# A change to a kernel

A Trainium2 kernel in raw Bass. Each change is traced through the code before it is run; then its result is given, and at the end why.

## The inputs

From the reference program:

~~~python
D_MODEL = 1024
BATCH = 1
SEQ = 512
DEPTH = 1
D_MIX = D_MODEL
ATT_HEADS = 8
ATT_KV_HEADS = 2
ATT_HEAD_DIM = 64
ATT_GROUP = ATT_HEADS // ATT_KV_HEADS
WINDOW = 128
ATT_BLOCK = WINDOW
ROPE_THETA = 10000.0
MLSTM_HEADS = 4
MLSTM_V_DIM = D_MIX // 2 // MLSTM_HEADS
MLSTM_QK_DIM = MLSTM_V_DIM // 2
MLSTM_CHUNK = 64
CONV_WIDTH = 4
F_BIAS_LO = 3.0
F_BIAS_HI = 6.0
PEER_HEADS = 8
PEER_KEYS = 128
PEER_EXPERTS = PEER_KEYS * PEER_KEYS
PEER_QUERY_DIM = 256
PEER_HALF = PEER_QUERY_DIM // 2
PEER_TOPK = 16
PEER_BLOCK = 64
N_MOD = 6
NORM_EPS = 1e-6
ATT_WIDTH = ATT_HEADS * ATT_HEAD_DIM
ATT_KV_WIDTH = ATT_KV_HEADS * ATT_HEAD_DIM
MLSTM_QK_WIDTH = MLSTM_HEADS * MLSTM_QK_DIM
MLSTM_WIDTH = MLSTM_HEADS * MLSTM_V_DIM
IN_SIZES = (ATT_WIDTH, ATT_KV_WIDTH, ATT_KV_WIDTH, MLSTM_QK_WIDTH, MLSTM_QK_WIDTH, MLSTM_WIDTH, MLSTM_HEADS, MLSTM_HEADS, MLSTM_WIDTH)
IN_SPLITS = tuple(int(s) for s in np.cumsum(IN_SIZES)[:-1])
D_IN = int(sum(IN_SIZES))
~~~

The reference program's inputs, by name, type and shape:

~~~text
x: float32 [1, 512, 1024]
c: float32 [1, 1024]
positions: int32 [1, 512]
w_mod: float32 [1, 1024, 6144]
b_mod: float32 [1, 6144]
g_pre_mix: float32 [1, 1024]
g_post_mix: float32 [1, 1024]
w_in: float32 [1, 1024, 2312]
conv_w: float32 [1, 4, 512]
b_igate: float32 [1, 4]
b_fgate: float32 [1, 4]
mlstm_norm_g: float32 [1, 4, 128]
att_sinks: float32 [1, 8]
w_out: float32 [1, 1024, 1024]
g_pre_ffn: float32 [1, 1024]
g_post_ffn: float32 [1, 1024]
peer_wq: float32 [1, 1024, 2048]
peer_keys1: float32 [1, 8, 128, 128]
peer_keys2: float32 [1, 8, 128, 128]
peer_u: float32 [1, 16384, 1024]
peer_v: float32 [1, 16384, 1024]
~~~

## The kernel

This version passes the check below. Parts that the changes do not touch are left out, as marked.

~~~python
from contextlib import ExitStack
import concourse.bass as bass
from concourse import mybir
F32 = mybir.dt.float32
F32R = mybir.dt.float32r
I32 = mybir.dt.int32
U32 = mybir.dt.uint32
ALU = mybir.AluOpType
ACT = mybir.ActivationFunctionType
AX = mybir.AxisListType.X
P = 128
T = 512
NT = T // P
D = 1024
DC = D // P
HEADS, KV, DH = 8, 2, 64
GROUP = HEADS // KV
MH, MV, MQ = 4, 128, 64
TAPS = 4
NEG = -1.0e30
EPS = 1e-6
PI = 3.141592653589793
TWO_PI_HI, TWO_PI_MID = 6.28125, 0.0019350051879882812
TWO_PI_LO = 2 * PI - TWO_PI_HI - TWO_PI_MID
ROUND = 12582912.0
C_AQ, C_AK, C_MQ, C_MV, C_MI, C_MF, C_MO, C_END = 0, 512, 768, 1280, 1792, 1796, 1800, 2312
SHIFT1, SCALE1, GATE1, SHIFT2, SCALE2, GATE2 = range(6)
PH, PK, PTOP = 8, 128, 16
NE = PK * PK
NBLK = NE // P
CAND = [(a, b) for a in range(PTOP) for b in range(PTOP) if (a + 1) * (b + 1) <= PTOP]
NCAND = len(CAND)
K = PH * PTOP
NA, NB = P, 64
T0 = NA + NB
TD = T - T0
KB = K * NB // P
GT = 4
GSTEPS = TD // GT
TB = 20
NTB = TD // TB
BG = 8
NBG = NBLK // BG
NHOT = 4
RING = 4
PE_BLOCK, PE_STEP = 4.8, 0.92
LEAD = 56
SEL_AT = {0: 12, 1: 26, 2: 32, 3: 39}
G_END = LEAD - 6
LESS = 40
DVE_BEHIND = 11.0
ROWS_LEAD, ROWS_TAIL = (14, 20), 68
NF = NBLK - LEAD
END = LEAD + 2 + NBLK
ORDER = list(range(LEAD, NBLK)) + list(range(LEAD))
TILES = [0, 2, 3, 1]
RG = 6
NROWS = 2 * (K + KB)
STEPS_OF = {1: NB // GT, 2: P // GT, 3: P // GT}
EIDX_B_AT = RG
LATE = 2
def tile_of(m):
    return 1 if m < STEPS_OF[1] else 2 if m < STEPS_OF[1] + STEPS_OF[2] else 3
def spread(n, turns):
    at = [i * n // len(turns) for i in range(len(turns) + 1)]
    return {t: at[i + 1] - at[i] for i, t in enumerate(turns)}
def gate_steps():
    steps, m = [[] for _ in range(LEAD)], 0
    ends = {1: SEL_AT[2], 2: SEL_AT[3], 3: G_END}
    for t in (1, 2, 3):
        for it, n in spread(STEPS_OF[t], range(SEL_AT[t] + 1, ends[t] + 1)).items():
            steps[it] = list(range(m, m + n))
            m += n
    return steps
def rows_by_turn():
    n = dict.fromkeys(range(END), 0)
    n |= spread(ROWS_LEAD[0], range(SEL_AT[0] + 2, SEL_AT[3] + 1))
    n |= spread(ROWS_LEAD[1], range(SEL_AT[3] + 1, G_END + 2))
    n |= spread(NROWS - sum(ROWS_LEAD) - ROWS_TAIL, range(LEAD, NBLK))
    n |= spread(ROWS_TAIL, range(NBLK, END - 1))
    return n
STEPS, ROWS_AT = gate_steps(), rows_by_turn()
TURN_OF = [turn for turn in range(END) for _ in range(ROWS_AT[turn])]
class Chain:
    def __init__(self, eng, sem):
        self.eng, self.sem, self.n = eng, sem, 0
    def put(self, ins):
        self.n += 1
        ins.then_inc(self.sem, 1)
    def wait(self):
        self.eng.wait_ge(self.sem, self.n)
    def __call__(self, ins):
        self.put(ins)
        self.wait()
class Banks:
    def __init__(self, psum, order, full, free):
        self.psum, self.full, self.free, self.n = psum, full, free, len(full)
        self.number = {name: i for i, name in enumerate(order)}
        assert len(self.number) == len(order)
    def __call__(self, *name):
        return self.psum[:, self.number[name] % self.n, :]
    def wait_free(self, pe, *name):
        k = self.number[name]
        if k >= self.n:
            pe.wait_ge(self.free[k % self.n], k // self.n)
    def wait_full(self, eng, *name):
        k = self.number[name]
        eng.wait_ge(self.full[k % self.n], k // self.n + 1)
    def wait_released(self, eng, *name):
        k = self.number[name]
        eng.wait_ge(self.free[k % self.n], k // self.n + 1)
    def done(self, ins, *name):
        ins.then_inc(self.full[self.number[name] % self.n], 1)
    def release(self, ins, *name):
        ins.then_inc(self.free[self.number[name] % self.n], 1)
def rsqrt(nc, step, y, a, half_a, t):
    step(nc.vector.tensor_scalar(t.bitcast(U32), a.bitcast(U32), 1, None, ALU.logical_shift_right))
    step(nc.vector.tensor_scalar(y.bitcast(I32), t.bitcast(I32), -1.0, float(0x5F3759DF), ALU.mult, ALU.add))
    step(nc.vector.tensor_scalar(half_a, a, -0.5, None, ALU.mult))
    for _ in range(3):
        step(nc.vector.tensor_tensor(t, y, y, ALU.mult))
        step(nc.vector.tensor_tensor(t, t, half_a, ALU.mult))
        step(nc.vector.scalar_tensor_tensor(out=y, in0=t, scalar=1.5, in1=y, op0=ALU.add, op1=ALU.mult))
def mix_block(nc, A, keep):
    x_sb, hT, ident, cols, gg2 = keep["x"], keep["hT"], keep["ident"], keep["cols"], keep["gg2"]
    with ExitStack() as ctx:
        def sb(name, shape, dt=F32):
            return ctx.enter_context(nc.sbuf_tensor(name, shape, dt))
        def sem(name):
            return ctx.enter_context(nc.semaphore(name))
        mods = [("mod", s, h) for h in range(2) for s in (SCALE1, SHIFT1)]
        mods += [("mod", s, h) for s in (GATE1, SCALE2, SHIFT2, GATE2) for h in range(2)]
        mod_no = {m: i for i, m in enumerate(mods)}
        EARLY, BESIDE = 3, 10
        slabs = mods[0:2] + [("in", C_MQ)] + mods[2:EARLY] + [("in", C_AQ), ("in", C_AK), ("in", C_MV), ("in", C_MO)]
        slabs += mods[BESIDE:] + [("out", h) for h in range(2)]
        NW = 3
# ... lines 138 to 142 left out
        modg = lambda s: [("modg", s, h) for h in range(2)]
        av_of = lambda n: [("av", n, g) for g in range(KV)]
        order = [("rows",)] + [("xT", c) for c in range(DC)]
        order += [("modc", SCALE1, 0), ("modc", SHIFT1, 0)]
        order += [("mq", j) for j in range(4)] + [("modc", SCALE1, 1), ("modc", SHIFT1, 1)]
        order += [(k, t) for k in ("aq", "kv") for t in range(NT)]
        order += modg(GATE1) + [("gi",), ("gf",)] + [("mv", t) for t in range(NT)] + [("modc", SCALE2, h) for h in range(2)]
        order += [("qT", t) for t in range(NT)] + [("kT",), ("gcol",)] + [("rb", h) for h in range(MH)]
        order += scores(0) + mscore(0) + [("modc", SHIFT2, h) for h in range(2)] + [("mo", 0)] + scores(1) + [("mo", 1)]
        order += probsT(0) + av_of(0) + mvalue(0) + mscore(1) + [("mo", 2)]
        order += scores(2) + probsT(1) + av_of(1) + mvalue(1) + mscore(2) + [("mo", 3)]
        order += scores(3) + probsT(2) + av_of(2) + mvalue(2) + mscore(3) + modg(GATE2)
        order += probsT(3) + av_of(3) + mvalue(3)
        out_of = lambda t: [("out", h, t) for h in range(2)]
        h2T_of = lambda t: [("h2T", t, i) for i in range(2)]
        order += out_of(0) + out_of(1) + [("mixT", c) for c in range(4, 8)]
        order += out_of(2) + h2T_of(0) + out_of(3) + h2T_of(1) + h2T_of(2) + h2T_of(3)
        last_use = {("in", C_MQ): ("mq", 3), ("in", C_AQ): ("aq", 3), ("in", C_AK): ("kv", 3),
                    ("in", C_MV): ("mv", 3), ("in", C_MO): ("mo", 3)}
        last_use |= {("out", h): ("out", h, 3) for h in range(2)}
        psum = ctx.enter_context(nc.psum_tensor("mix_psum", [P, 8, 512], F32))
# ... lines 164 to 182 left out
        I_, F_, E_, LF, B_, M_, R_, CS = range(8)
# ... lines 184 to 186 left out
        both = sb("both", [P, NT, D])
# ... lines 188 to 203 left out
        TRI = [0, 4, 7, 9]
# ... lines 205 to 213 left out
        bk = Banks(psum, order, bank_full, bank_free)
# ... lines 215 to 219 left out
        S = {n: sem(n) for n in names}
        block = ctx.enter_context(nc.Block())
        def slab_of(name):
            if name[0] == "mod" and EARLY <= mod_no[name] < BESIDE:
                return x_sb[:].rearrange("p t (i n) -> p (t i) n", i=2)
            return slab[:, slab_no[name] % NW, :, :]
        def wait_slab(pe, name):
            n = slab_no[name]
            pe.wait_ge(slab_in[n % NW], 16 * (n // NW + 1))
        def att_turned(copy, eng, n, g):
            bk.wait_full(eng, "av", n, g)
            src = bk("av", n, g).rearrange("p (c i q) -> p c i q", i=2, q=P)
            for i in range(2):
                rows_ = slice(i * DH, (i + 1) * DH)
                ins = copy(att_T[rows_, 2 * g:2 * g + 2, n * P:(n + 1) * P], src[rows_, :, i, :])
            bk.release(ins, "av", n, g)
        def x_new(t):
            return late[:, t * D:(t + 1) * D]
# ... lines 238 to 266 left out
        def _(pool):
# ... lines 268 to 270 left out
            pool.dma_start(bias_if[:, 1:2], A["b_fgate"].rearrange("a h -> h a"), allow_slow_non_contiguous=True).then_inc(S["small_in"], 16)
            step(nc.gpsimd.memset(ident[:], 0.0))
            nc.gpsimd.affine_select(out=ident[:], in_=ident[:], compare_op=ALU.not_equal, fill=1.0, base=0,
                                    pattern=[[-1, P]], channel_multiplier=1).then_inc(S["consts"], 1)
            nc.gpsimd.memset(conv_in[:, :, 0:3], 0.0).then_inc(S["conv_pad"], 1)
# ... lines 276 to 287 left out
            for name in mods[EARLY:BESIDE]:
                if mod_no[name] > EARLY:
                    pool.wait_ge(S["mods_made"], mod_no[name])
                c0 = name[1] * D + name[2] * 512
                pool.dma_start(slab_of(name), A["w_mod"][0, :, c0:c0 + 512].rearrange("(c p) n -> p c n", p=P)
                               ).then_inc(S["beside_in"], 16)
            for h in range(MH):
                bk.wait_released(pool, "rb", h)
                nc.gpsimd.affine_select(out=r_diag[:, h, :, :], in_=r_all[:, h, :].rearrange("p (b t) -> p b t", b=NT),
                                        compare_op=ALU.is_ge, fill=NEG, base=0, pattern=[[0, NT], [1, P]],
                                        channel_multiplier=-1).then_inc(S["diag_done"], 1)
        CONSTS = 6
        @block.tensor
        def _(pe):
            mm, tr = nc.tensor.matmul, nc.tensor.transpose
            pe.wait_ge(S["consts"], 1)
            pe.wait_ge(S["rows_in"], 80)
            bk.done(tr(bk("rows")[:, 0:88], rows, ident[0:88, 0:88]), "rows")
            pe.wait_ge(S["xn_ready"], NT)
            for c in range(DC):
                bk.wait_free(pe, "xT", c)
                for t in range(NT):
                    last = tr(bk("xT", c)[:, t * P:(t + 1) * P], both[:, t, c * P:(c + 1) * P], ident[:])
                bk.done(last, "xT", c)
            def mod_columns(s, h):
                bk.wait_free(pe, "modc", s, h)
                pe.wait_ge(S["mods_made"], mod_no[("mod", s, h)] + 1)
                for j in range(4):
                    last = mm(bk("modc", s, h)[:, j:j + 1], mod_sum[:, mod_no[("mod", s, h)] % 4, j * P:(j + 1) * P],
                              ones[:, 0:1], start=True, stop=True)
                bk.done(last, "modc", s, h)
            def mod_rows(s):
                for h in range(2):
                    pe.wait_ge(S["mods_made"], mod_no[("mod", s, h)] + 1)
                    bk.wait_free(pe, "modg", s, h)
                    bk.done(mm(bk("modg", s, h), ones[:], mod_sum[:, mod_no[("mod", s, h)] % 4, :], start=True, stop=True), "modg", s, h)
            pe.wait_ge(S["consts"], CONSTS)
            mod_columns(SCALE1, 0)
            mod_columns(SHIFT1, 0)
            w = slab_of(("in", C_MQ))
            wait_slab(pe, ("in", C_MQ))
            order_of_gates = (("gi", C_MI), ("gf", C_MF))
            for half in range(2):
                if half == 1:
                    mod_columns(SCALE1, 1)
                    mod_columns(SHIFT1, 1)
                pe.wait_ge(S["hT_ready"], 4 * half + 4)
                for j in range(4):
                    if half == 0:
                        bk.wait_free(pe, "mq", j)
                    for c in range(4 * half, 4 * half + 4):
                        last = mm(bk("mq", j), w[:, c, j * P:(j + 1) * P], hT[:, c, :], start=(c == 0), stop=(c == DC - 1))
                    if half == 1:
                        bk.done(last, "mq", j)
            for kind, c0, width in (("aq", C_AQ, 512), ("kv", C_AK, 256)):
                w = slab_of(("in", c0))
                wait_slab(pe, ("in", c0))
                for t in range(NT):
                    bk.wait_free(pe, kind, t)
                    for c in range(DC):
                        last = mm(bk(kind, t)[:, 0:width], hT[:, c, t * P:(t + 1) * P], w[:, c, 0:width],
                                  start=(c == 0), stop=(c == DC - 1))
                    bk.done(last, kind, t)
            mod_rows(GATE1)
            w = slab_of(("in", C_MV))
            wait_slab(pe, ("in", C_MV))
            for name, col in order_of_gates:
                bk.wait_free(pe, name)
                for c in range(DC):
                    last = mm(bk(name)[0:MH, :], w[:, c, col - C_MV:col - C_MV + MH], hT[:, c, :],
                              start=(c == 0), stop=(c == DC - 1))
                bk.done(last, name)
            def wide_product(kind, c0, t):
                w = slab_of(("in", c0))
                if t == 0:
                    wait_slab(pe, ("in", c0))
                bk.wait_free(pe, kind, t)
                for c in range(DC):
                    last = mm(bk(kind, t), hT[:, c, t * P:(t + 1) * P], w[:, c, 0:512], start=(c == 0), stop=(c == DC - 1))
                bk.done(last, kind, t)
            for t in range(NT):
                wide_product("mv", C_MV, t)
            for h in range(2):
                mod_columns(SCALE2, h)
            for t in range(NT):
                pe.wait_ge(S["qrot_done"], t + 1)
                bk.wait_free(pe, "qT", t)
                for j in range(GROUP):
                    last = tr(bk("qT", t)[:, j * P:(j + 1) * P], q_rot[:, t, j * P:(j + 1) * P], ident[:])
                bk.done(last, "qT", t)
            pe.wait_ge(S["krot_done"], NT)
            bk.wait_free(pe, "kT")
            for t in range(NT):
                last = tr(bk("kT")[:, t * P:(t + 1) * P], k_rot[:, t, :], ident[:])
            bk.done(last, "kT")
            pe.wait_ge(S["gates_done"], 1)
            bk.wait_free(pe, "gcol")
            for t in range(NT):
                for i, row in enumerate((CS, M_)):
                    last = tr(bk("gcol")[:, t * 8 + i * 4:t * 8 + i * 4 + 4], gate[:, row, t * P:(t + 1) * P], ident[0:MH, 0:MH])
            bk.done(last, "gcol")
            pe.wait_ge(S["consts"], CONSTS)
            for h in range(MH):
                bk.wait_free(pe, "rb", h)
                bk.done(mm(bk("rb", h), pick[:, h, :], gate[:, R_, :], start=True, stop=True), "rb", h)
            def att_scores(n):
                k0 = max(n - 1, 0) * P
                wide_ = (n + 1) * P - k0
                bk.wait_released(pe, "qT", n)
                bk.wait_released(pe, "kT")
                for name in scores(n):
                    _, _, g, jp = name
                    bk.wait_free(pe, *name)
                    for i in range(2):
                        last = mm(bk(*name)[:, i * wide_:(i + 1) * wide_], qT[g * DH:(g + 1) * DH, n, jp * 2 + i, :],
                                  kT[g * DH:(g + 1) * DH, k0:k0 + wide_], start=True, stop=True)
                    bk.done(last, *name)
            def att_values(n):
                pe.wait_ge(S["att_normed"], n + 1)
                blocks = 1 if n == 0 else 2
                for i, name in enumerate(probsT(n)):
                    bk.wait_free(pe, *name)
                    for hh in range(2):
                        for b in range(blocks):
                            at = (hh * blocks + b) * P
                            last = tr(bk(*name)[:, at:at + P], sc[:, n % 2, 2 * i + hh, b * P:(b + 1) * P], ident[:])
                    bk.done(last, *name)
                for name in probsT(n):
                    bk.wait_released(pe, *name)
                pe.wait_ge(S["v_done"], NT)
                for g in range(KV):
                    bk.wait_free(pe, "av", n, g)
                    for b in range(blocks):
                        last = mm(bk("av", n, g).rearrange("p (h q) -> p h q", h=GROUP),
                                  v_att[:, n - blocks + 1 + b, g, :, :].rearrange("p a d -> p (a d)"),
                                  pT[:, g * GROUP:(g + 1) * GROUP, b, :], start=(b == 0), stop=(b == blocks - 1))
                    bk.done(last, "av", n, g)
            def mlstm_scores(h):
                pe.wait_ge(S["mqk_ready"], 1)
                p0 = (h % 2) * MQ
                for s in range(NT):
                    bk.wait_free(pe, "ms", h, s)
                    bk.done(mm(bk("ms", h, s)[:, 0:T - s * P], mqk[p0:p0 + MQ, 2 + h // 2, s * P:(s + 1) * P],
                               mqk[p0:p0 + MQ, h // 2, s * P:T], start=True, stop=True), "ms", h, s)
            def mlstm_values(h):
                for s in range(NT):
                    bk.wait_released(pe, "ms", h, s)
                    bk.wait_released(pe, "mv", s)
                for i in range(2):
                    bk.wait_free(pe, "mv2", h, i)
                    for tt in range(2):
                        t = 2 * i + tt
# ... lines 440 to 446 left out
            for h in range(2):
                mod_columns(SHIFT2, h)
            wide_product("mo", C_MO, 0)
            att_scores(1)
# ... lines 451 to 459 left out
            wide_product("mo", C_MO, 3)
            att_scores(3)
            att_values(2)
            mlstm_values(2)
            mlstm_scores(3)
            mod_rows(GATE2)
            att_values(3)
            mlstm_values(3)
            def mix_T(c):
                bk.wait_free(pe, "mixT", c)
                for t in range(NT):
                    last = tr(bk("mixT", c)[:, t * P:(t + 1) * P], both[:, t, c * P:(c + 1) * P], ident[:])
                bk.done(last, "mixT", c)
            def out_product(t, chunks):
                for h in range(2):
                    if chunks[0] == 0:
                        bk.wait_free(pe, "out", h, t)
                    for c in chunks:
                        mixed = att_T[:, c, t * P:(t + 1) * P] if c < 4 else rr[:, c, t * P:(t + 1) * P]
                        last = mm(bk("out", h, t), mixed, slab_of(("out", h))[:, c, 0:512],
                                  start=(c == 0), stop=(c == DC - 1))
                    if chunks[-1] == DC - 1:
                        bk.done(last, "out", h, t)
            def h2_T(t):
                pe.wait_ge(S["xn2_ready"], t + 1)
                for i in range(2):
                    bk.wait_free(pe, "h2T", t, i)
                    for k in range(4):
                        c = 4 * i + k
                        last = tr(bk("h2T", t, i)[:, k * P:(k + 1) * P], x_new(t)[:, c * P:(c + 1) * P], ident[:])
                    bk.done(last, "h2T", t, i)
            for n in range(NT):
                for g in range(KV):
                    bk.wait_released(pe, "av", n, g)
            for h in range(2):
                wait_slab(pe, ("out", h))
            for t in range(2):
                out_product(t, range(4))
            pe.wait_ge(S["mh_done"], 1)
            for c in range(4, DC):
                mix_T(c)
            for c in range(4, DC):
                bk.wait_released(pe, "mixT", c)
            for t in range(2):
                out_product(t, range(4, DC))
            out_product(2, range(DC))
            h2_T(0)
            out_product(3, range(DC))
            for t in range(1, NT):
                h2_T(t)
        @block.scalar
        def _(act):
# ... lines 512 to 526 left out
            for j in range(4):
                bk.wait_full(act, "mq", j)
                bk.release(func(conv_in[:, j, 3:3 + T], bk("mq", j), ACT.Copy), "mq", j)
            act.wait_ge(S["conv_done"], 1)
            func(wide, mqk[:], ACT.Sigmoid).then_inc(S["silu_e"], 1)
# ... lines 532 to 547 left out
            def att_exp(n):
                act.wait_ge(S["att_max"], n + 1)
                keys = P if n == 0 else 2 * P
                for h in range(HEADS):
                    func(sc[:, n % 2, h, 0:keys], sc[:, n % 2, h, 0:keys], ACT.Exp, bias=mx[:, n % 2, 1, h:h + 1],
                         accum_out=mx[:, n % 2, 3, h:h + 1])
                func(mx[:, n % 2, 4, :], mx[:, n % 2, 2, :], ACT.Exp).then_inc(S["att_exp"], 1)
            def probs_T(n):
                blocks = 1 if n == 0 else 2
                for i in range(2):
                    name = ("pT", n, i)
                    bk.wait_full(act, *name)
                    if n and i == 0:
                        for g in range(KV):
                            bk.wait_full(act, "av", n - 1, g)
                    ins = func(pT[:, 2 * i:2 * i + 2, 0:blocks, :],
                               bk(*name)[:, 0:2 * blocks * P].rearrange("p (h b q) -> p h b q", h=2, b=blocks), ACT.Copy)
                    bk.release(ins, *name)
                att_turned(lambda out, in_: func(out, in_, ACT.Copy), act, n, 0)
            def decays(h):
                act.wait_ge(S["diag_done"], h + 1)
                for s in range(NT):
                    k = h * NT + s - 2
                    if k >= 0:
                        bk.wait_released(act, "ms", k // NT, k % NT)
                    bias = gcol[:, s, h:h + 1]
                    ins = func(decay[:, s % 2, 0:P], r_diag[:, h, s, :], ACT.Exp, bias=bias)
                    if s < NT - 1:
                        ins = func(decay[:, s % 2, P:T - s * P], r_all[:, h, (s + 1) * P:T], ACT.Exp, bias=bias)
                    ins.then_inc(S["decay_done"], 1)
            def out_gate(t):
                bk.wait_full(act, "mo", t)
                bk.release(func(o_gate[:, t, :], bk("mo", t), ACT.Copy), "mo", t)
# ... lines 581 to 602 left out
            def mix_squares(t):
                for h in range(2):
                    bk.wait_full(act, "out", h, t)
                    func(sc[:, 0, 0:2, :], bk("out", h, t).rearrange("p (a b) -> p a b", a=2), ACT.Square,
                         accum_out=stat[:, 0, 2 * t + h:2 * t + h + 1]).then_inc(S["mix_sq"], 1)
                    act.wait_ge(S["mix_sq"], 2 * t + h + 1)
            def h2_modulated(t, i):
                bk.wait_full(act, "h2T", t, i)
                for k in range(4):
                    c = 4 * i + k
                    ins = func(hT[:, c, t * P:(t + 1) * P], bk("h2T", t, i)[:, k * P:(k + 1) * P], ACT.Identity,
                               scale=cols[:, SCALE2 * 8 + c:SCALE2 * 8 + c + 1], bias=cols[:, SHIFT2 * 8 + c:SHIFT2 * 8 + c + 1])
                bk.release(ins, "h2T", t, i)
            for t in range(3):
                mix_squares(t)
# ... lines 618 to 624 left out
        def _(dve):
            v = nc.vector
            step = Chain(dve, S["dve_chain"])
            def mean_to_rstd(width, n, at=0):
                row = lambda i: stat[:, i, at:at + n]
                step(v.tensor_scalar(row(2), row(0), 1.0 / width, EPS, ALU.mult, ALU.add))
                rsqrt(nc, step, row(1), row(2), row(3), row(4))
# ... lines 632 to 642 left out
            def mod_sum_of(k):
# ... lines 644 to 649 left out
                if k >= 4:
                    _, s, h = mods[k - 4]
                    bk.wait_full(dve, "modg" if s in (GATE1, GATE2) else "modc", s, h)
                step(v.tensor_scalar(dst, w[:, 0, 0:512], cols[:, 80:81], None, ALU.mult))
                for c in range(1, DC):
# ... lines 655 to 660 left out
            def mod_col(s, h):
                a = s * 8 + 4 * h
                bk.wait_full(dve, "modc", s, h)
                ins = v.tensor_tensor(cols[:, a:a + 4], bk("modc", s, h)[:, 0:4], cols[:, a:a + 4], ALU.add)
                bk.release(ins, "modc", s, h)
                bk.wait_released(dve, "modc", s, h)
            def mod_scale(s, h, g0):
                a, g0 = s * 8 + 4 * h, g0 + 4 * h
                step(v.scalar_tensor_tensor(out=cols[:, a:a + 4], in0=cols[:, a:a + 4], scalar=1.0, in1=cols[:, g0:g0 + 4],
                                            op0=ALU.add, op1=ALU.mult))
            def mod_row(s, dst, g):
                for half in range(2):
                    at = slice(half * 512, half * 512 + 512)
                    bk.wait_full(dve, "modg", s, half)
                    ins = v.tensor_tensor(dst[:, at], bk("modg", s, half), dst[:, at], ALU.add)
                    bk.release(ins, "modg", s, half)
                    bk.wait_released(dve, "modg", s, half)
                    step(v.tensor_tensor(dst[:, at], dst[:, at], g[:, at], ALU.mult))
            for h in range(2):
# ... lines 680 to 682 left out
                mod_scale(SCALE1, h, 48)
                mod_col(SHIFT1, h)
                for c in range(4 * h, 4 * h + 4):
                    bk.wait_released(dve, "xT", c)
                    v.tensor_scalar(hT[:, c, :], hT[:, c, :], cols[:, 8 * SCALE1 + c:8 * SCALE1 + c + 1],
                                    cols[:, 8 * SHIFT1 + c:8 * SHIFT1 + c + 1], ALU.mult, ALU.add).then_inc(S["hT_ready"], 1)
            dve.wait_ge(S["small_in"], 48)
            dve.wait_ge(S["bc_in"], 6 * 16)
# ... lines 691 to 714 left out
            for j in range(4):
                bk.wait_released(dve, "mq", j)
                acc = mqk[:, j, :]
                step(v.tensor_scalar(acc, conv_in[:, j, 0:T], cols[:, 64 + j:65 + j], None, ALU.mult))
# ... lines 719 to 729 left out
            for t in range(NT):
                bk.wait_full(dve, "aq", t)
                src = bk("aq", t).rearrange("p (g j d) -> p g j d", g=KV, j=GROUP)
                dst = q_rot[:, t, :].rearrange("p (j g d) -> p g j d", g=KV, j=GROUP)
                for g in range(KV):
# ... lines 735 to 738 left out
                    if g == KV - 1:
                        bk.release(ins, "aq", t)
                        bk.wait_released(dve, "aq", t)
                    else:
                        step(ins)
# ... lines 744 to 821 left out
            def att_norm(n):
                keys = P if n == 0 else 2 * P
                m = mx[:, n % 2, :, :]
                dve.wait_ge(S["att_exp"], n + 1)
                step(v.tensor_tensor(m[:, 5, :], m[:, 3, :], m[:, 4, :], ALU.add))
                step(v.reciprocal(m[:, 5, :], m[:, 5, :]))
                v.tensor_tensor(sc[:, n % 2, :, 0:keys], sc[:, n % 2, :, 0:keys],
                                m[:, 5, :].unsqueeze(2).broadcast_to([P, HEADS, keys]), ALU.mult).then_inc(S["att_normed"], 1)
            def att_out(n):
                blocks = 1 if n == 0 else 2
                for i in range(2, 4):
                    name = ("pT", n, i)
                    bk.wait_full(dve, *name)
                    if n and i == 2:
                        for g in range(KV):
                            bk.wait_full(dve, "av", n - 1, g)
                    ins = v.tensor_copy(pT[:, 2 * i:2 * i + 2, 0:blocks, :],
                                        bk(*name)[:, 0:2 * blocks * P].rearrange("p (h b q) -> p h b q", h=2, b=blocks))
                    bk.release(ins, *name)
                att_turned(v.tensor_copy, dve, n, 1)
            def mlstm_weights(h):
                if h >= 2:
                    bk.wait_full(dve, "mv2", h - 2, 1)
                for s in range(NT):
                    n = T - s * P
                    bk.wait_full(dve, "ms", h, s)
                    dve.wait_ge(S["decay_done"], NT * h + s + 1)
                    ins = v.scalar_tensor_tensor(out=pm[:, h % 2, TRI[s] * P:TRI[s] * P + n], in0=bk("ms", h, s)[:, 0:n],
                                                 scalar=MQ ** -0.5, in1=decay[:, s % 2, 0:n], op0=ALU.mult, op1=ALU.mult)
                    bk.release(ins, "ms", h, s)
# ... lines 852 to 901 left out
            for t in range(NT):
# ... lines 903 to 917 left out
                v.tensor_scalar(x_new(t), x_sb[:, t, :], stat[:, 1, 12 + t:13 + t], None, ALU.mult).then_inc(S["xn2_ready"], 1)
            bk.wait_full(dve, "h2T", 3, 1)
            for c in range(4, DC):
                ins = v.tensor_scalar(hT[:, c, 3 * P:T], bk("h2T", 3, 1)[:, (c - 4) * P:(c - 3) * P],
                                      cols[:, SCALE2 * 8 + c:SCALE2 * 8 + c + 1], cols[:, SHIFT2 * 8 + c:SHIFT2 * 8 + c + 1],
                                      ALU.mult, ALU.add)
            bk.release(ins, "h2T", 3, 1)
def largest(v, step, rows):
    for values, indices, src, spare in rows:
# ... lines 927 to 939 left out
RECTS = [(0, 1, 0, 8), (1, 1, 0, 4), (2, 2, 0, 2), (4, 4, 0, 1),
         (0, 1, 8, 8), (1, 1, 4, 4), (2, 1, 2, 3), (3, 1, 2, 2), (4, 1, 1, 2), (5, 3, 1, 1), (8, 8, 0, 1)]
FIRST = sum(nr * nb for r, nr, b0, nb in RECTS[:4])
def query_block(nc, A, keep, s_all):
    hT, ident, hH, hL, h_rows = keep["hT"], keep["ident"], keep["hH"], keep["hL"], keep["h_rows"]
    val, idx = keep["val"], keep["idx"]
    with ExitStack() as ctx:
        def sb(name, shape, dt=F32):
            return ctx.enter_context(nc.sbuf_tensor(name, shape, dt))
        def sem(name):
            return ctx.enter_context(nc.semaphore(name))
        M = 2 * PH
# ... lines 952 to 954 left out
        psum = ctx.enter_context(nc.psum_tensor("query_psum", [P, 8, 512], F32))
# ... lines 956 to 964 left out
        bk = Banks(psum, order, bank_full, bank_free)
# ... lines 966 to 969 left out
        def _(sp):
            for s in range(M // 2):
                if s == 1:
                    for half, name in enumerate(("peer_keys1", "peer_keys2")):
                        sp.dma_start(keys[:].rearrange("p (h two) d -> p h two d", two=2)[:, :, half, :],
                                     A[name][0].rearrange("h k d -> k h d")).then_inc(keys_in, 16)
                if s >= 2:
                    sp.wait_ge(wq_lo, s - 1)
                sp.dma_start(wq[:, s % 2, :, :], A["peer_wq"][0, :, s * 2 * P:(s + 1) * 2 * P]
                             .rearrange("(c p) n -> p c n", p=P)).then_inc(wq_in[s % 2], 16)
            for n in range(RING):
                sp.dma_start(keep["ring"][:, n, :], A["peer_u"][0, n * P:(n + 1) * P, :]).then_inc(keep["u_in"][n], 16)
# ... lines 982 to 986 left out
            def high(s):
                act.wait_ge(wq_in[s % 2], 16 * (s // 2 + 1))
                if s >= 2:
                    bk.wait_full(act, "q", 2 * s - 3)
                func(wqH[:, s % 2, :, :], wq[:, s % 2, :, :], ACT.Copy).then_inc(wq_hi, 1)
# ... lines 992 to 1011 left out
        def _(pool):
            for s in range(M // 2):
                pool.wait_ge(wq_hi, s + 1)
                nc.gpsimd.tensor_tensor(wqL[:, s % 2, :, :], wq[:, s % 2, :, :], wqH[:, s % 2, :, :].bitcast(F32),
                                        ALU.subtract).then_inc(wq_lo, 1)
# ... lines 1017 to 1019 left out
            step = Chain(dve, top_chain)
            for c in range(0, DC, 2):
                dve.wait_ge(h_hi, c // 2 + 1)
                v.tensor_tensor(hL[:, c:c + 2, :], hT[:, c:c + 2, :], hH[:, c:c + 2, :].bitcast(F32), ALU.subtract).then_inc(h_lo, 1)
            for m in range(M):
                bk.wait_full(dve, "s", m)
                ins = v.tensor_copy(s_all[:, m, :, :], bk("s", m).rearrange("p (t k) -> p t k", t=NT))
                bk.release(ins, "s", m)
                bk.wait_released(dve, "s", m)
                if m < M - LATE:
                    largest(v, step, [(val[:, t, 0, m, :], idx[:, t, m, :], s_all[:, m, t, :], rest[:, t, :]) for t in range(NT)])
        @block.tensor
        def _(pe):
            mm, tr = nc.tensor.matmul, nc.tensor.transpose
            for i in range(2):
                for k in range(4):
                    last = tr(bk("h", i)[:, k * P:(k + 1) * P], hT[:, 4 * i + k, 0:P], ident[:])
                bk.done(last, "h", i)
            for i in range(2):
                for k in range(4):
                    last = tr(bk("hb", i)[0:NB, k * P:(k + 1) * P], hT[:, 4 * i + k, NA:NA + NB], ident[:])
                bk.done(last, "hb", i)
            def query(m):
                s = m // 2
                pe.wait_ge(wq_hi, s + 1)
                bk.wait_free(pe, "q", m)
                at = slice((m % 2) * P, (m % 2) * P + P)
                for c in range(DC):
                    if m == 0:
                        pe.wait_ge(h_lo, c // 2 + 1)
                    for h in (hH, hL):
                        mm(bk("q", m), wqH[:, s % 2, c, at], h[:, c, :], start=(c == 0 and h is hH), stop=False)
                pe.wait_ge(wq_lo, s + 1)
                for c in range(DC):
                    last = mm(bk("q", m), wqL[:, s % 2, c, at], hH[:, c, :], start=False, stop=(c == DC - 1))
                bk.done(last, "q", m)
            query(0)
            pe.wait_ge(keys_in, 32)
            for i in range(4):
                bk.wait_free(pe, "keys", i)
                for k in range(4):
                    last = tr(bk("keys", i)[:, k * P:(k + 1) * P], keys[:, 4 * i + k, :], ident[:])
                bk.done(last, "keys", i)
            for m in range(M):
                if m + 1 < M:
                    query(m + 1)
                bk.wait_released(pe, "q", m)
                bk.wait_released(pe, "keys", m // 4)
                bk.wait_free(pe, "s", m)
                for t in range(NT):
# ... lines 1070 to 1072 left out
def peer_block(nc, A, keep, s_all, S_dram, G_dram, out):
    x_sb, gg2, ident, hH, hL, h_rows = (keep[n] for n in ("x", "gg2", "ident", "hH", "hL", "h_rows"))
    val, idx, ub = keep["val"], keep["idx"], keep["ring"]
    with ExitStack() as ctx:
        def sb(name, shape, dt=F32):
            return ctx.enter_context(nc.sbuf_tensor(name, shape, dt))
        def sem(name):
            return ctx.enter_context(nc.semaphore(name))
        def sems(name, n):
            return [sem(f"{name}{i}") for i in range(n)]
        M = 2 * PH
# ... lines 1084 to 1095 left out
        H = sb("hi_slots", [P, 2, D], F32R)
        L = sb("lo_slots", [P, 2, D], F32R)
# ... lines 1098 to 1100 left out
        both = spare[:, 0:M * NCAND].rearrange("p (x n) -> p x n", x=M)
# ... lines 1102 to 1119 left out
        ps = ctx.enter_context(nc.psum_tensor("peer_psum", [P, 8, 512], F32))
# ... lines 1121 to 1133 left out
        def rows_of(j):
            q = j % RG
            return keep["hT"][:].rearrange("p (q a) t -> p q (a t)", q=4)[:, q, :] if q < 4 else more_rows[:, q - 4, :]
        def y_of(t, h):
            return y0[:, 0, h * 512:(h + 1) * 512] if t == 0 else ps[:, 6 + h, :] if t == 1 else y_bank(t - 2, h)
        def slot_of(w):
            return 1 if w < NF - 1 else (w - NF + 1) % 2
        def wait_slot(eng, w):
            if w == 0:
                eng.wait_ge(u_done, LEAD)
            elif w < NF - 1:
                eng.wait_ge(v_done, w)
            elif w == NF - 1:
                eng.wait_ge(u_done, NBLK)
            else:
                eng.wait_ge(v_done, w - 1)
# ... lines 1150 to 1152 left out
            def load_u(n):
                sp.dma_start(ub[:, n % RING, :], A["peer_u"][0, n * P:(n + 1) * P, :]).then_inc(u_in[n % RING], 16)
            def load_v(w):
                sp.dma_start(vb[:, w % RING, :], A["peer_v"][0, ORDER[w] * P:(ORDER[w] + 1) * P, :]).then_inc(v_in[w % RING], 16)
            def load_g(i):
                sp.dma_start(gbuf[:, i % 2, :, :, :].rearrange("p q b t -> p (q b t)"),
                             G_dram[ORDER[BG * i] // BG].rearrange("p q n -> p (q n)")).then_inc(g_in[i % 2], 16)
# ... lines 1160 to 1218 left out
        def _(act):
            func = nc.scalar.activation
            def lead_high(n):
                act.wait_ge(u_turned, n + 1)
                if n >= 2:
                    act.wait_ge(u_done, n - 1)
                func(H[:, n % 2, :], uT_of(n % 2), ACT.Copy).then_inc(u_high, 1)
            def lead_low(n):
                act.wait_ge(u_less, n + 1)
                func(L[:, n % 2, :], uT_of(n % 2), ACT.Copy).then_inc(u_low, 1)
            def gelu(n, bank):
                act.wait_ge(u_done, n + 1)
                if 2 <= n < LEAD + 2:
                    act.wait_ge(s_stored[n % 2], 16 * (n // 2))
                elif n >= LEAD + 2:
                    act.wait_ge(a_ready, n - 1 - LEAD)
                func(act_out[:, n % 2, :], ps[:, bank, 0:TD], ACT.Gelu).then_inc(s_ready, 1)
            def stage_gates(m):
                q, t0 = m // (TB // GT), GT * (m % (TB // GT))
                act.wait_ge(g_full, m + 1)
                if t0 == 0 and q >= 2:
                    act.wait_ge(g_stored[q % 2], 16 * (q // 2))
                func(stage[:, q % 2, :, t0:t0 + GT], ps[:, 6 + m % 2, :].rearrange("p (i t) -> p i t", t=GT), ACT.Copy).then_inc(g_staged, 1)
            def value_high(w):
                act.wait_ge(v_in[w % RING], 16 * (w // RING + 1))
                wait_slot(act, w)
                func(H[:, slot_of(w), :], vb[:, w % RING, :], ACT.Copy).then_inc(v_hi, 1)
            func(minus_one[:], ident[:], ACT.Copy, scale=-1.0).then_inc(consts, 1)
            lead_high(0)
            lead_low(0)
# ... lines 1249 to 1298 left out
        def _(pe):
            mm, tr = nc.tensor.matmul, nc.tensor.transpose
            def wait_low(n):
                if n < LESS:
                    pe.wait_ge(u_low, n + 1)
                else:
                    pe.wait_ge(u_low_late, n - LESS + 1)
            def lead_turn(n):
                b = n % 2
                pe.wait_ge(u_in[n % RING], 16 * (n // RING + 1))
                if n >= 2:
                    wait_low(n - 2)
                for c in range(DC):
                    last = mm(uT_of(b)[:, c * P:(c + 1) * P], ub[:, n % RING, c * P:(c + 1) * P], ident[:], is_transpose=True,
                              start=(c % 4 == 0), stop=(c % 4 == 3), skip_group_check=True)
                last.then_inc(u_turned, 1)
            def lead_less(n):
                pe.wait_ge(u_high, n + 1)
                for i in range(2):
                    last = mm(ps[:, 2 * (n % 2) + i, :], minus_one[:], H[:, n % 2, i * 512:(i + 1) * 512],
                              start=False, stop=True, skip_group_check=True)
                last.then_inc(u_less, 1)
            def scores_high(bank, b):
                for c in range(DC):
                    for h in (hH, hL):
                        mm(ps[:, bank, 0:TD], H[:, b, c * P:(c + 1) * P], h[:, c, T0:T], start=(c == 0 and h is hH), stop=False)
            def scores_low(bank, b):
                for c in range(DC):
                    last = mm(ps[:, bank, 0:TD], L[:, b, c * P:(c + 1) * P], hH[:, c, T0:T], start=False, stop=(c == DC - 1))
                last.then_inc(u_done, 1)
            def gates(m):
                pe.wait_ge(hot_dve, m + 1)
                if m >= 2:
                    pe.wait_ge(g_staged, m - 1)
                for k in range(GT):
                    last = mm(ps[:, 6 + m % 2, :].rearrange("p (i t) -> p t i", t=GT)[:, k, :], onehot[:, m % NHOT, k, 0, :],
                              onehot[:, m % NHOT, k, 1, :], start=True, stop=True)
                last.then_inc(g_full, 1)
            def turn_choice(t):
                pe.wait_ge(sel_ready, t + 1)
                pe.wait_ge(g_staged, sum(STEPS_OF[k] for k in range(1, t)))
                for i in range(3):
                    src = sel[:, t - 1, i, :] if i < 2 else top[:, t, :, :].rearrange("p h k -> p (h k)")
                    last = tr(ps[:, 6, i * P:(i + 1) * P], src, ident[:])
                last.then_inc(selT_full, 1)
            pe.wait_ge(consts, 1)
# ... lines 1345 to 1362 left out
            def turn(n, half):
                for c in range(4):
                    last = tr(ps[:, 6 + (n + half) % 2, c * P:(c + 1) * P], ub[:, n % RING, (4 * half + c) * P:(4 * half + c + 1) * P], ident[:])
                last.then_inc((half_turned, u_turned)[half], 1)
            def value(w, part):
# ... lines 1368 to 1419 left out
        def _(dve):
# ... lines 1421 to 1427 left out
            v.memset(fold[:, NB:2 * NB], 0.0)
            v.tensor_tensor(fold[:, 0:NB], ident[:, 0:NB], ident[:, NB:P], ALU.add)
            pairs = ident[:].rearrange("p (t i) -> p t i", i=2)
            step(v.tensor_tensor(fold[:, 2 * NB:3 * NB], pairs[:, :, 0], pairs[:, :, 1], ALU.add))
            rows_taken = 0
# ... lines 1433 to 1461 left out
            def settle(t):
                tops, s = top[:, t, :, :], lambda i: tsum[:, i, t, :]
                dve.wait_ge(gate_exp, t + 1)
                step(v.tensor_reduce(s(0), tops, AX, ALU.add))
                step(v.reciprocal(s(1), s(0)))
                ins = v.tensor_tensor(tops, tops, s(1).unsqueeze(2).broadcast_to([P, PH, PTOP]), ALU.mult)
                if t == 1:
                    step(ins)
                    ins = v.tensor_copy(gate_b[0:NB, :], tops.rearrange("p h k -> p (h k)")[0:NB, 0:KB])
                ins.then_inc(sel_ready, 1)
            def choice_turned(t):
                dve.wait_ge(selT_full, t)
                d0, n, c0 = (0, NB, NB) if t == 1 else (NB + (t - 2) * P, P, 0)
                at = slice(d0, d0 + n)
                v.tensor_copy(selT[:, :, at], ps[:, 6, 0:3 * P].rearrange("p (i t) -> p i t", i=3)[:, :, c0:c0 + n]).then_inc(selT_done, 1)
                dve.wait_ge(selT_done, t)
            def hot_rows(m):
                b, d0 = m % NHOT, GT * m
                if m >= NHOT:
                    dve.wait_ge(g_full, m - NHOT + 1)
                v.tensor_tensor(onehot[:, b, :, 0, :], iota[:].unsqueeze(1).broadcast_to([P, GT, P]),
                                selT[:, 0, d0:d0 + GT].unsqueeze(2).broadcast_to([P, GT, P]), ALU.is_equal)
                for k in range(GT):
                    d = d0 + k
                    ins = v.tensor_scalar(onehot[:, b, k, 1, :], iota[:], selT[:, 1, d:d + 1], selT[:, 2, d:d + 1], ALU.is_equal, ALU.mult)
                ins.then_inc(hot_dve, 1)
            def lead_low(n):
                b = n % 2
                dve.wait_ge(u_high, n + 1)
                v.tensor_tensor(L[:, b, :], uT_of(b), H[:, b, :].bitcast(F32), ALU.subtract).then_inc(u_low_late, 1)
            clock, due, blk = DVE_BEHIND, 0.0, 0
            def lead_block():
# ... lines 1494 to 1510 left out
                for _ in range(ROWS_AT[it]):
                    take_row()
                    clock += 1.14
            def beside(us, cap):
                nonlocal clock
                clock += us
                while clock >= due and blk < cap:
                    lead_block()
            for t in range(NT):
# ... lines 1520 to 1526 left out
                for r, nr, b0, nb in RECTS:
# ... lines 1528 to 1530 left out
                    at += nr * nb
                    beside(0.27, cap)
                step.wait()
                largest(v, step, [(top[:, t, h, :], pos[:, h, :], cv[:, h, :], work[:, h, :]) for h in range(PH)])
# ... lines 1535 to 1568 left out
            def value_low(w):
                dve.wait_ge(v_hi, w + 1)
                s = slot_of(w)
                v.tensor_tensor(L[:, s, :], vb[:, w % RING, :], H[:, s, :].bitcast(F32), ALU.subtract).then_inc(v_lo, 1)
# ... lines 1573 to 1625 left out
def build(nc, A, out):
    with ExitStack() as ctx:
        def sb(name, shape, dt=F32):
            return ctx.enter_context(nc.sbuf_tensor(name, shape, dt))
        keep = dict(x=sb("x_sb", [P, NT, D]), hT=sb("hT", [P, DC, T]), ident=sb("ident", [P, P]),
                    cols=sb("cols", [P, 88]), gg2=sb("gg2", [P, D]))
        S_dram = nc.dram_tensor("gelu_table", (LEAD, P, TD), F32, kind="Internal").ap()
        G_dram = nc.dram_tensor("gate_table", (NBG, P, NTB, BG * TB), F32, kind="Internal").ap()
# ... lines 1634 to 1636 left out
        keep["u_in"] = [ctx.enter_context(nc.semaphore(f"u_in{i}")) for i in range(RING)]
# ... lines 1638 to 1645 left out
_INS = ["x", "c", "positions", "w_mod", "b_mod", "g_pre_mix", "g_post_mix", "w_in", "conv_w", "b_igate", "b_fgate",
        "mlstm_norm_g", "att_sinks", "w_out", "g_pre_ffn", "g_post_ffn", "peer_wq", "peer_keys1", "peer_keys2",
        "peer_u", "peer_v"]
def kernel(**inputs):
# ... lines 1650 to 1654 left out
    for name in _INS:
        a = np.ascontiguousarray(inputs[name])
        arrays[f"in_{name}"] = a
        A[name] = nc.dram_tensor(f"in_{name}", a.shape, mybir.dt.from_np(a.dtype), kind="ExternalInput").ap()
    inv = np.float32(10000.0) ** (-np.arange(0, DH, 2, dtype=np.float32) / np.float32(DH))
    arrays["in_inv_freq"] = inv.astype(np.float32)
    A["inv_freq"] = nc.dram_tensor("in_inv_freq", inv.shape, F32, kind="ExternalInput").ap()
    out = nc.dram_tensor("out_0", (1, T, D), F32, kind="ExternalOutput").ap()
# ... lines 1663 to 1666 left out
~~~

## The check

Each version is built for the chip and then run in the instruction-level simulator with its race detector on. The run must end, and the outputs must be finite and agree with the reference within bounds. A version can fail by a data race, a semaphore race, a deadlock, NaN or inf, wrong values, a read of memory that it has not written, or a refusal by the build. The simulator fills memory that was never written with NaN and refuses most reads of bytes that still belong to an earlier tile.

## Change 1, to the kernel above

~~~diff
--- before.py
+++ after.py
@@ -309,8 +309,12 @@
                 for t in range(NT):
                     last = tr(bk("xT", c)[:, t * P:(t + 1) * P], both[:, t, c * P:(c + 1) * P], ident[:])
                 bk.done(last, "xT", c)
-            def mod_columns(s, h):
+            def turn_ident(bank, n):
+                for _ in range(n):
+                    tr(bank[:, 0:P], ident[:], ident[:])
+            def mod_columns(s, h, beside=0):
                 bk.wait_free(pe, "modc", s, h)
+                turn_ident(bk("modc", s, h), beside)
                 pe.wait_ge(S["mods_made"], mod_no[("mod", s, h)] + 1)
                 for j in range(4):
                     last = mm(bk("modc", s, h)[:, j:j + 1], mod_sum[:, mod_no[("mod", s, h)] % 4, j * P:(j + 1) * P],
@@ -323,7 +327,9 @@
                     bk.done(mm(bk("modg", s, h), ones[:], mod_sum[:, mod_no[("mod", s, h)] % 4, :], start=True, stop=True), "modg", s, h)
             pe.wait_ge(S["consts"], CONSTS)
             mod_columns(SCALE1, 0)
-            mod_columns(SHIFT1, 0)
+            mod_columns(SHIFT1, 0, 40)
+            bk.wait_free(pe, "mq", 0)
+            turn_ident(bk("mq", 0), 16)
             w = slab_of(("in", C_MQ))
             wait_slab(pe, ("in", C_MQ))
             order_of_gates = (("gi", C_MI), ("gf", C_MF))
@@ -331,6 +337,8 @@
                 if half == 1:
                     mod_columns(SCALE1, 1)
                     mod_columns(SHIFT1, 1)
+                    bk.wait_free(pe, "aq", 0)
+                    turn_ident(bk("aq", 0), 16)
                 pe.wait_ge(S["hT_ready"], 4 * half + 4)
                 for j in range(4):
                     if half == 0:
@@ -412,6 +420,9 @@
                             at = (hh * blocks + b) * P
                             last = tr(bk(*name)[:, at:at + P], sc[:, n % 2, 2 * i + hh, b * P:(b + 1) * P], ident[:])
                     bk.done(last, *name)
+                if n:
+                    bk.wait_free(pe, "av", n, 0)
+                    turn_ident(bk("av", n, 0), 24 if n < 3 else 16)
                 for name in probsT(n):
                     bk.wait_released(pe, *name)
                 pe.wait_ge(S["v_done"], NT)
@@ -481,6 +492,9 @@
                     if chunks[-1] == DC - 1:
                         bk.done(last, "out", h, t)
             def h2_T(t):
+                if t == 3:
+                    bk.wait_free(pe, "h2T", t, 0)
+                    turn_ident(bk("h2T", t, 0), 64)
                 pe.wait_ge(S["xn2_ready"], t + 1)
                 for i in range(2):
                     bk.wait_free(pe, "h2T", t, i)
@@ -1041,8 +1055,11 @@
                 bk.done(last, "hb", i)
             def query(m):
                 s = m // 2
+                bk.wait_free(pe, "q", m)
+                if m == 0:
+                    for _ in range(24):
+                        tr(bk("q", m)[:, 0:P], ident[:], ident[:])
                 pe.wait_ge(wq_hi, s + 1)
-                bk.wait_free(pe, "q", m)
                 at = slice((m % 2) * P, (m % 2) * P + P)
                 for c in range(DC):
                     if m == 0:
~~~

### Trace

**Step 1. Hunks in order.**
- `turn_ident(bank, n)` is new: n transposes of `ident` into columns 0:128 of a PSUM bank, with no increment.
- `mod_columns` gains `beside=0` and calls `turn_ident` on its own "modc" bank after `wait_free`.
- `mod_columns(SHIFT1, 0, 40)`: 40 transposes into that bank. Then `wait_free` for ("mq", 0) and 16 transposes into its bank, before the wait on slab C_MQ.
- Half 1 of the mq loop: `wait_free` for ("aq", 0) and 16 transposes there, before `hT_ready` 8.
- `att_values(n)`, n = 1..3: `wait_free` for ("av", n, 0) and 24, 24, 16 transposes, before the probsT release waits.
- `h2_T(3)`: `wait_free` for ("h2T", 3, 0) and 64 transposes, before `xn2_ready` 4.
- `query(m)`: `wait_free` moves above the `wq_hi` wait. For m = 0, 24 transposes go into the q bank between them.

**Step 2. Is the new instruction legal, and are its inputs written?** `tr(bank[:, 0:P], ident[:], ident[:])` has [128,128] F32 SBUF inputs and a [128,128] F32 PSUM output. That is 512 bytes inside one 2 KiB bank. The kernel's own `tr(bk("xT", c)[:, t * P:(t + 1) * P], both[...], ident[:])` has the same shapes and dtypes. `ident` is made by the pool engine's `memset` and `affine_select`, the latter carrying `.then_inc(S["consts"], 1)`. The PE waits `consts` 1 and then `consts` CONSTS = 6 before the first `turn_ident`. Two operands that are the same tensor are both reads, so they do not conflict. `tr` is bound in the enclosing `_(pe)` before any call, and `query` has its own `tr` in its block. Operands are sound.

**Step 3. Bank numbers at the start.** `order` gives rows = 0, xT 0..7 = 1..8, modc SCALE1 0 = 9, modc SHIFT1 0 = 10, mq 0..3 = 11..14, modc SCALE1 1 = 15, modc SHIFT1 1 = 16, aq 0 = 17. `len(full)` is set in lines left out; the tensor has 8 banks, and 8 is used here. The banks are then: SHIFT1 0 in 2, mq in 3..6, SCALE1 1 in 7, SHIFT1 1 in 0, aq 0 in 1.

**Step 4. SHIFT1 0, 40 transposes.** Could bank 2 still be read as xT 1? `wait_free` waits `free[2] >= 10 // 8 = 1`, which is xT 1's release, and it stands before `turn_ident`. After the 40 come four `mm(... [:, j:j+1] ..., start=True, stop=True)` over columns 0..3. The Trainium skill's PSUM page says a first matmul clears the written bits of its bank and overwrites, so no identity value is added. DVE reads only `[:, 0:4]`, after `full[2]`, which the last mm raises. The TensorE page states that matmuls start and complete in program order, so all 40 earlier writes are finished by that increment. Columns 4..127 hold identity rubbish that nobody reads.

**Step 5. mq 0, 16 transposes.** `wait_free` waits `free[3] >= 1`, xT 2's release. All xT fills were issued before this point, and their consumers need nothing later from the PE; the SCALE1 0 column path already ran on PE. Inside the loop the same wait repeats at j = 0, harmlessly. The first product has `start=(c == 0)` and covers all 512 columns, so it overwrites. Half 0 issues the transposes before opening any mq group, so no partial sum lies in bank 3.

**Step 6. aq 0 in the middle of open groups.** This one is sharper: mq 0..3 are open in banks 3..6 across the halves. Could a transpose clear their bits? It writes bank 1, and a clear covers only the bank written. `wait_free` needs `free[1] >= 17 // 8 = 2`: xT 0, then modc SCALE1 0. The second comes from `mod_col(SCALE1, 0)` on DVE in its h = 0 turn. Could that release wait on PE work after the new line? It needs only `full[1]` from `mod_columns(SCALE1, 0)`, issued long before. `hT_ready` 4, already waited on by the PE in half 0, also lies after it in DVE's printed order. So the wait is met. Later `("aq", 0)` waits the same value and starts with `start=(c == 0)` over 512 columns. The full counter of bank 1 is untouched because the transposes do not call `bk.done`.

**Step 7. att_values.** Its original sequence is probsT transposes with `done`, four `wait_released`, `v_done`, then `wait_free(av, n, 0)`. No increment stands between those waits, so moving one of them first cannot create a cycle that was not there: the PE had to pass all of them anyway before signalling again. Does the early write hit probsT data? `order` appends `probsT(n) + av_of(n)`. av n 0 follows directly after those names (`probs_T` and `att_out` together use pT indices 0..3), so pT takes the four preceding numbers and four other banks. The previous user of av's bank, eight numbers back, is released before `free` reaches the count. Counts in one bank are serial, since each fill waits for the prior release, so another name's release cannot stand in. That holds for n = 1, n = 2 and n = 3 alike. For n = 0 the branch is skipped. The value product then has `start=(b == 0)` across h × q = 4 × 128 = 512 columns, overwriting the identity.

**Step 8. Readers with two instructions.** `att_turned` copies twice and releases on the second copy; both are on one strict FIFO engine. `out_gate` and `mlstm_weights` release on the reading instruction. The engines' release lines in att_soft and mlstm_out are left out. The same count already guarded a PE write into the same bank; yet the old write also followed the probsT releases. A release means its reader has finished, so nothing printed needs that extra order.

**Step 9. h2_T(3).** Numbers back from h2T 3 0: h2T 2 1, 2 0, 1 1, 1 0, out 1 3, out 0 3, h2T 0 1, h2T 0 0. The wait is therefore for h2T 0 0's release, made by `h2_modulated(0, 0)` after its four reads. As in step 7, it is only exchanged with `xn2_ready` 4, with nothing signalled between. h2T 3 0 is then filled by four transposes over all 512 columns before `done`. `x_new(3)` is not read early, because the `xn2_ready` wait stays before the real transposes. Out 3's banks, which DVE may be reading, are two others.

**Step 10. query.** For m ≥ 1 only two waits change places. The products still follow both, and neither wait's source needs a PE signal between them. For m = 0, q 0's number is in left-out lines; `wait_free` precedes the write whatever it is. If it is below 8 it waits for nothing, so does an old reader from the mix block remain? The h and hb transposes already write PSUM at block start without a semaphore, and the mix block sits in its own closed `nc.Block` and ExitStack. If q 0 shared a bank with h or hb, `wait_free` would demand its release. `hT` and `ident` stay in `keep`, so `ident` is alive and unchanged. `start=(c == 0 and h is hH)` then overwrites the columns.

**Step 11. Weighing.** Every added write is preceded by the bank's own `wait_free` and followed by a start-flagged or transposing overwrite before `done`. No increment is added and no counter shifts. The riskiest access is the aq 0 write amid open mq groups. `bk.wait_free(pe, "aq", 0)`, with value 2 on bank 1, closes it. The remaining doubt lies in the left-out order and release lines. The forecast is that the version passes.

Verdict before the run: it passes the check (chance of passing: 94 in 100).

### Result

The version passed the check. It also gave the right result on a Trainium2 chip.

## Why change 1 passed

A near version failed with a data race:

~~~text
PsumBankConflict: PSUM bank conflict (core 0): PE WRITE(mix_psum) and the earlier Activation READ(mix_psum) both use PSUM bank 3, partitions 0-31, and nothing orders them: the earlier instruction is Activation instruction #9 and engine PE is only synchronized with Activation instructions through #8.
Prior Instruction I-1157 : ACT Activation wait:S[bank_full3]>=1 out=[dt.float32@hT_set+1024:[[4096, 128], [1, 512]]] in=[dt.float32@mix_psum_set+1536:[[4096, 128], [1, 512]], 0, 1, 0] func=ActivationFunctionType.Copy  update:S[bank_free3]++1
[cut]
~~~

From that version to this one:

~~~diff
--- before.py
+++ after.py
@@ -329,4 +329,5 @@
             mod_columns(SCALE1, 0)
             mod_columns(SHIFT1, 0, 40)
+            bk.wait_free(pe, "mq", 0)
             turn_ident(bk("mq", 0), 16)
             w = slab_of(("in", C_MQ))
~~~

The easiest place to break is the 16 transposes into ("mq", 0)'s bank. Its number in `order` is 11, so with 8 banks it is bank 3, last filled as xT 2 (number 3). An identity transpose there must not start while that fill is still being read. `bk.wait_free(pe, "mq", 0)` waits for `free[3] >= 1`, the release of xT 2, before `turn_ident(bk("mq", 0), 16)`.

The near version lacks only that line. Its message names a PE write against the Activation read I-1157, which reads `mix_psum_set+1536`, that is bank 3, writes `hT_set+1024`, that is `hT[:, 2, :]`, and updates `bank_free3`. PE was synchronized only through Activation instruction #8, while the read is #9. The wait for ("modc", SHIFT1, 0) covers bank 2 and xT 1, likely #8. The existing `wait_free` inside `for j in range(4)` comes after the added transposes, too late to guard them.

The rule comes from the message and the PSUM page: two engines may not use one bank and quadrant unordered. The rubbish left in the bank is harmless because the mq product begins with `start=(c == 0)` over all 512 columns, and TensorE matmuls complete in program order. The near version on a chip: not run.

The trace in hindsight. The forecast was right. Step 5 decided it: it takes bank 3, `free[3] >= 1` and xT 2's release, and sees that the wait precedes the transposes. The near message confirms bank 3 and that reader. The counts in steps 3, 4, 6 and 9 recompute: aq 0 is number 17, bank 1, value 2, and h2T 3 0 reuses the bank of h2T 0 0. Steps 3, 8 and 10 rested partly on left-out lines: the bank count, the releases in att_soft and mlstm_out, and q 0's number. The pass settles those for the simulator, and the chip run gave the right result.

To carry over. When filler matmuls or transposes are put into a PSUM bank ahead of its real product, check that the wait for the bank's previous reader stands before the filler itself, and that the real product starts afresh over every column later read.
